# A change to a kernel

A Trainium2 kernel in raw Bass. Each change is traced through the code before it is run; then its result is given, and at the end why.

## The inputs

From the reference program:

~~~python
D_MODEL = 1024
BATCH = 1
SEQ = 1024
DEPTH = 1
CHUNK = 64
HEAD_DIM = 64
SB_HEADS = 8
SB_WIDTH = SB_HEADS * HEAD_DIM
SW_Q_HEADS = 8
SW_KV_HEADS = 2
SW_GROUP = SW_Q_HEADS // SW_KV_HEADS
SW_WIDTH = SW_Q_HEADS * HEAD_DIM
SW_KV_WIDTH = SW_KV_HEADS * HEAD_DIM
WINDOW = 128
WINDOW_CHUNKS = WINDOW // CHUNK
Q_BLOCK = 128
N_BRANCH = 2
IN_WIDTH = 3 * SB_WIDTH + SW_WIDTH + 2 * SW_KV_WIDTH + N_BRANCH * D_MODEL
IN_SPLITS = (SB_WIDTH, 2 * SB_WIDTH, 3 * SB_WIDTH,
             3 * SB_WIDTH + SW_WIDTH,
             3 * SB_WIDTH + SW_WIDTH + SW_KV_WIDTH,
             3 * SB_WIDTH + SW_WIDTH + 2 * SW_KV_WIDTH,
             3 * SB_WIDTH + SW_WIDTH + 2 * SW_KV_WIDTH + D_MODEL)
PEER_HEADS = 8
PEER_NKEYS = 128
PEER_EXPERTS = PEER_NKEYS * PEER_NKEYS
PEER_QDIM = 256
PEER_HALF = PEER_QDIM // 2
PEER_TOPK = 16
PEER_BLOCK = 128
RMS_EPS = 1e-6
kernel_name = 'hybrid_sb_swa_peer_adaln_block'
_drawn_inputs = setup_inputs
def setup_inputs(seed: int = 0) -> dict:
    key = jax.random.key(seed)
    ks = jax.random.split(key, 16)
    f32 = jnp.float32
    d = D_MODEL
    return {
        'x': jax.random.normal(ks[0], (BATCH, SEQ, d), f32),
        'c': jax.random.normal(ks[1], (BATCH, d), f32),
        'w_ada': jax.random.normal(ks[2], (DEPTH, d, 6 * d), f32) * d ** -0.5,
        'b_ada': jax.random.normal(ks[3], (DEPTH, 6 * d), f32) * 0.01,
        'norm1_g': 1.0 + 0.02 * jax.random.normal(ks[4], (DEPTH, d), f32),
        'w_in': jax.random.normal(ks[5], (DEPTH, d, IN_WIDTH), f32) * d ** -0.5,
        'sb_proj': jax.random.normal(ks[6], (DEPTH, SB_WIDTH, d), f32) * SB_WIDTH ** -0.5,
        'sw_proj': jax.random.normal(ks[7], (DEPTH, SW_WIDTH, d), f32) * SW_WIDTH ** -0.5,
        'sw_sinks': jax.random.normal(ks[8], (DEPTH, SW_Q_HEADS), f32),
        'w_out': jax.random.normal(ks[9], (DEPTH, d, d), f32) * d ** -0.5,
        'norm2_g': 1.0 + 0.02 * jax.random.normal(ks[10], (DEPTH, d), f32),
        'peer_wq': jax.random.normal(ks[11], (DEPTH, d, PEER_HEADS * PEER_QDIM), f32) * d ** -0.5,
        'peer_sub_keys': jax.random.normal(ks[12], (DEPTH, PEER_HEADS, 2, PEER_NKEYS, PEER_HALF), f32) * PEER_HALF ** -0.5,
        'peer_u': jax.random.normal(ks[13], (DEPTH, PEER_EXPERTS, d), f32) * d ** -0.5,
        'peer_v': jax.random.normal(ks[14], (DEPTH, PEER_EXPERTS, d), f32) * PEER_HEADS ** -0.5,
        'final_g': 1.0 + 0.02 * jax.random.normal(ks[15], (d,), f32),
    }
def setup_inputs(seed=0):
    import zlib
    import numpy as np
    out = dict(_drawn_inputs(seed))
    spreads = {}
    factors = {'b_ada': 3.125,
     'norm1_g': 3.929,
     'sw_sinks': 187.392,
     'norm2_g': 10.487,
     'final_g': 22.541}
    for name, (base, spread) in spreads.items():
        noise = np.random.default_rng([zlib.crc32(name.encode()), seed]).standard_normal(out[name].shape)
        drawn = base * np.exp(spread * noise) if base else spread * noise
        out[name] = jnp.asarray(drawn.astype(out[name].dtype))
    for name, factor in factors.items():
        out[name] = (out[name] * factor).astype(out[name].dtype)
    return out
~~~

## The kernel

This version passes the check below. Parts that the changes do not touch are left out, as marked.

~~~python
from contextlib import ExitStack
import numpy as np
import concourse.bass as bass
from concourse import mybir
F32 = mybir.dt.float32
U32 = mybir.dt.uint32
BF16 = mybir.dt.bfloat16
ALU = mybir.AluOpType
ACT = mybir.ActivationFunctionType
AX = mybir.AxisListType.X
P = 128
D = 1024
S = 1024
KT = D // P
NB = S // P
# ... lines 16 to 21 left out
BAND = 3 * CHUNK
HEADS = 8
# ... lines 24 to 32 left out
TILES = 4
QUARTERS = 4
PER_HEAD = TILES * QUARTERS
PER_BLOCK = HEADS * PER_HEAD
WBUFS = 8
# ... lines 38 to 46 left out
SIGMOID, SQRT, EXP_LN, GELU = 2, 3, 6, 10
# ... lines 48 to 54 left out
def need(eng, sem, value):
    if value > 0:
        eng.wait_ge(sem, value)
# ... lines 58 to 94 left out
    place, before, turn, last, count = [], [], [], {}, {}
# ... lines 96 to 153 left out
def slots_at():
    out = [0] * (NB * HEADS * 8)
# ... lines 156 to 159 left out
    for g in range(1, NG):
        w = plan(g)[:-LATE_QUERIES]
        end = GROUPS[g][0] * HEADS * 8 - LEAD
# ... lines 163 to 178 left out
PIECES = [(0, 0, 1), (0, 1, 2), (0, 2, 4), (0, 4, 6), (0, 6, 8)]
for _b in range(1, NB):
    PIECES += [(_b, h, h + 2) for h in range(0, HEADS, 2)]
PIECE_OF = {(b, h): i for i, (b, h0, h1) in enumerate(PIECES) for h in range(h0, h1)}
HALF_QUADS = 2 * 4 * 2
def pieces_at():
    out = {}
    for i, (blk, h0, h1) in enumerate(PIECES):
        first = (blk * HEADS + h0) * 8
# ... lines 188 to 190 left out
def build(nc, x, c8, g1c, w_all, w_ada, b_ada, g2, gf, sinks, sk, uv, consts, x1_dram, h2_dram, mod_dram, k_dram, v_dram, out):
    with ExitStack() as ctx:
# ... lines 193 to 198 left out
        acc = sb("acc", [P, D])
        x1b = sb("x1b", [P, D])
        gate2 = sb("gate2", [P, D])
        final_g = sb("final_g", [P, D])
        vals = [sb(f"vals{p}", [P, NMAX, HEADS, TOPK]) for p in range(2)]
        kidx = [sb(f"kidx{p}", [P, NMAX, HEADS, TOPK], U32) for p in range(2)]
# ... lines 205 to 214 left out
        gm = sb("gm", [P, 2, QUARTERS * 8, 32])
        dots = sb("dots", [P, 16])
        gl = sb("gl", [P, 2, TILES])
        wts = sb("wts", [P, WBUFS, 32])
# ... lines 219 to 234 left out
        pb = ctx.enter_context(nc.psum_tensor("pb", [P, 8, HALF], F32))
# ... lines 236 to 249 left out
        modp = acc[:].rearrange("p (a b) -> p a b", a=2)
        rowbuf = x1b[0:1, :].rearrange("p (a b) -> p a b", a=2)
# ... lines 252 to 280 left out
        gm_done = sem("gm_done")
# ... lines 282 to 284 left out
        dots_done, w_done, ring_free, acc_act, acc_dve = (sem(s) for s in ("dots_done", "w_done", "ring_free", "acc_act", "acc_dve"))
        in_x1, f_sum, f_square, f_rinv, f_rstd, f_done, out_stored = (sem(s) for s in ("in_res", "f_sum", "f_square", "f_rinv", "f_rstd", "f_done", "out_stored"))
# ... lines 287 to 295 left out
        kT, v = z(0, S), z(S, NB, P)
# ... lines 297 to 326 left out
        with nc.Block() as block:
            rate, steps = slots_at(), pieces_at()
            @block.sync
            def _(sp):
# ... lines 331 to 447 left out
                def first_copies(q):
                    need(sp, h2_out[0], 16)
                    for j in range(TILES):
                        sp.dma_start(h2r[32 * j:32 * j + 32, q, :], h2_dram[32 * q:32 * q + 32, :]).then_inc(in_h2r[q], 16)
                def rows_h2(b):
# ... lines 453 to 455 left out
                    sp.dma_start(x1b[:], h2_dram[b * P:(b + 1) * P, :]).then_inc(in_rows_h2, 16)
                def residual(b):
                    need(sp, f_square, b)
                    need(sp, copied, QUARTERS * min(b + 1, NB - 1))
                    need(sp, x1_out, 16 * GROUPS[place_of(b)[1]][1])
                    sp.dma_start(x1b[:], x1_dram[b * P:(b + 1) * P, :]).then_inc(in_x1, 16)
                def store(b):
                    need(sp, f_done, b + 1)
                    sp.dma_start(out[b * P:(b + 1) * P, :], acc[:]).then_inc(out_stored, 16)
# ... lines 465 to 484 left out
                sp.dma_start(gate2[:], mod_dram[0, 5 * D:6 * D].partition_broadcast(P)).then_inc(in_rows2, 16)
# ... lines 486 to 489 left out
                for g in range(NG):
                    a, b = GROUPS[g]
                    for blk in range(a, b):
                        for hq in range(HEADS * 8):
                            at = (blk - a) * HEADS * 8 + hq
                            if hq == 4 and blk:
                                residual(blk - 1)
                            if hq == 20 and blk:
                                store(blk - 1)
                            if hq == 44:
                                if blk + 1 < NB:
# ... lines 501 to 503 left out
                            for _ in range(rate[a * HEADS * 8 + at]):
                                next(background)
                store(NB - 1)
                sp.wait_ge(out_stored, 16 * NB)
            @block.gpsimd
            def _(pool):
# ... lines 510 to 521 left out
                for b in range(NB):
                    for h in range(HEADS):
                        piece = PIECE_OF[b, h]
                        first = PIECES[piece][1]
                        pool.wait_ge(published, piece + 1)
                        for q in range(QUARTERS):
                            for i in range(TILES):
                                need(pool, ring_free, n - RING + 1)
                                col = q * 8 + (h - first) * 4 + i
                                apart(pool, pool_steps)
                                pool.indirect_dma_start(ring[:, n % RING, :], None, uv,
                                                        bass.IndirectOffsetOnAxis(ap=idx4[:, piece % 2, col:col + 1], axis=0)
# ... lines 534 to 536 left out
            def _(pe):
# ... lines 538 to 651 left out
                def window(g):
# ... lines 653 to 669 left out
                    def scores(i):
# ... lines 671 to 676 left out
                        for e in range(2):
                            for j in range(4):
                                at = (j % 2) * BAND
                                m = pe.matmul(pb[:, 2 * e + j // 2, at + off:at + BAND], qb[64 * e:64 * e + 64, j, i * P:(i + 1) * P],
# ... lines 681 to 704 left out
                    for s in range(sw_slots(g)):
                        for i in range(n):
# ... lines 707 to 709 left out
                            elif k == 4:
                                flip(i, 0)
                            elif k == 6:
                                mix(i, 0)
                                flip(i, 1)
                            elif k == 8:
# ... lines 716 to 808 left out
                def add_up(n):
                    b, k = n // PER_BLOCK, n % PER_BLOCK
                    h, q, i = k // PER_HEAD, k % PER_HEAD // TILES, k % TILES
                    pe.wait_ge(w_done, n + 1)
                    if h == 0 and i == 0 and q % 2 == 0 and b:
                        pe.wait_ge(acc_act if q == 0 else acc_dve, 8 * b)
                    for f in range(4):
                        m = pe.matmul(pb[32 * f:32 * f + 32, 6 + q // 2, (q % 2) * 256:(q % 2 + 1) * 256], wts[:, n % WBUFS, :],
                                      ring[:, n % RING, D + 256 * f:D + 256 * (f + 1)],
                                      start=h == 0 and i == 0 and q % 2 == 0, stop=h == HEADS - 1 and i == TILES - 1, skip_group_check=True)
                    m.then_inc(ring_free, 1)
# ... lines 820 to 836 left out
                for g in range(NG):
                    a, b = GROUPS[g]
                    for at in range((b - a) * HEADS * 8):
                        quad = a * HEADS * 4 + at // 2
                        if at % 2 == 0 and quad:
                            for i in range(TILES):
                                add_up(TILES * (quad - 1) + i)
                        for _ in range(rate[a * HEADS * 8 + at]):
                            next(background)
                for i in range(TILES):
                    add_up(NB * PER_BLOCK - TILES + i)
            @block.scalar
            def _(act):
                link = Chain(act, act_own)
                loaded = [None]
                def tables(i):
                    if loaded[0] != i:
                        act.add_instruction(mybir.InstLoadActFuncSet(name=nc.get_next_instruction_name(), act_func_set_id=i,
                                                                     engine=mybir.EngineType.Activation, ins=[], outs=[]))
                        loaded[0] = i
                def modulation(js):
                    for j in js:
                        act.wait_ge(w_free, PART_AT["ada", 4 * j + 3][0] + 1)
                        need(act, m_sum, j - 1)
                        act.activation(modp[:, j % 2, :], pb[:, j % 4, :], ACT.Copy).then_inc(m_ev, 1)
                def norm_in(g):
# ... lines 863 to 870 left out
                    tables(SQRT)
# ... lines 872 to 878 left out
                def evacuate(g, i):
# ... lines 880 to 883 left out
                    for k in range(4):
                        op = act.activation(h_T(g)[:, k, i * P:(i + 1) * P], pb[:, 2 * (i % 2) + 1, k * P:(k + 1) * P], ACT.Identity,
                                            scale=scale_col[:, k:k + 1], bias=shift_col[:, k:k + 1])
                    op.then_inc(ht_act, 1)
                def stick(g):
# ... lines 889 to 891 left out
                    def logarithm(t, i):
                        c = CHUNK_BASE[g, t] + i
                        buf = spl[c % DEEP][:, 0:chunks[i][3] - chunks[i][2]]
                        tables(EXP_LN)
# ... lines 896 to 900 left out
                        act.activation(buf, buf, ACT.Exp, scale=-1.0).then_inc(e1_done, 1)
                        act.wait_ge(e1_done, c + 1)
                        act.activation(buf, buf, ACT.Ln, bias=1.0).then_inc(ln_done, 1)
                    def attention(t, i):
                        c, w = CHUNK_BASE[g, t] + i, chunks[i][3] - chunks[i][2]
                        tables(EXP_LN)
# ... lines 907 to 909 left out
                    for s in stick_slots(g):
# ... lines 911 to 915 left out
                        if t is not None:
                            act.wait_ge(pv_done, CHUNK_BASE[g, t] + 2 * b)
                            act.activation(ysb(g)[:, t, :], pb[:, Y_BANK, 0:t_], ACT.Copy).then_inc(y_taken, 1)
                        t = pair_at(g, s + 2)
                        if t is not None:
                            act.wait_ge(w_free, part(g, AT_SB + 3 * t) + 1)
                            need(act, z_done, CHUNK_BASE[g, t])
                            act.activation(qT[:, 0:t_], pb[:, QKV_BANK, 0:t_], ACT.Copy, scale=SCALE).then_inc(qk_act, 1)
                        t = pair_at(g, s + 1)
                        if t is not None:
# ... lines 926 to 928 left out
                            act.activation(kT[:, a * P:b * P], pb[:, QKV_BANK, 0:t_], ACT.Copy).then_inc(qk_act, 1)
                        yield
                def window(g):
# ... lines 932 to 936 left out
                    for i in range(6):
                        if i in (0, 2):
                            act.wait_ge(w_free, part(g, AT_SW + i) + 1)
                            act.activation(qb[:, i, 0:t_], pb[:, i, 0:t_], ACT.Copy).then_inc(sw_act, 1)
                        if i == 4:
                            act.wait_ge(w_free, part(g, AT_SW + i) + 1)
                            act.activation(kb[:, CHUNK:CHUNK + t_], pb[:, i, 0:t_], ACT.Copy).then_inc(sw_act, 1)
                        yield
                    def exponentials(i):
                        blk = a + i
                        off = CHUNK if blk == 0 else 0
                        tables(EXP_LN)
# ... lines 949 to 954 left out
                    def take(i, r):
# ... lines 956 to 958 left out
                        op = act.activation(pTo, pb[:, 4, :].rearrange("p (h t) -> p h t", h=4), ACT.Copy)
                        if blk:
                            op = act.activation(pTp[64:128], pb[64:128, 5, :].rearrange("p (h t) -> p h t", h=4), ACT.Copy)
                        op.then_inc(pt_act, 1)
                    for s in range(sw_slots(g)):
                        for i in reversed(range(n)):
# ... lines 965 to 967 left out
                            elif k == 5:
                                take(i, 0)
                            elif k == 7:
                                take(i, 1)
                            elif k == 8:
                                act.wait_ge(ysw_done, 2 * (a + i) + 2)
                                act.activation(ysw(g)[:, :, i * P:(i + 1) * P], pb[:, 5, :].rearrange("p (j t) -> p j t", j=4), ACT.Copy).then_inc(ysw_taken, 1)
                        yield
                def merge(g):
                    t_ = T(g)
                    for u in range(8):
# ... lines 979 to 981 left out
                        tables(SIGMOID)
# ... lines 983 to 988 left out
                def first_gate(k):
                    tables(SIGMOID)
# ... lines 991 to 997 left out
                def output(g):
# ... lines 999 to 1003 left out
                        act.activation(h2b[i % 2], xr[:, i, :], ACT.Square, accum_out=stats[:, 12 + i:13 + i]).then_inc(squares2, 1)
                        yield
                    tables(SQRT)
                    act.wait_ge(rinv2, g + 1)
                    act.activation(stats[:, 20:20 + n], stats[:, 16:16 + n], ACT.Sqrt).then_inc(rstd2, 1)
                    yield
                    yield
                    for i in range(n):
                        act.wait_ge(tr2_mm, 2 * (a + i) + 1)
                        act.activation(h2_T(g)[:, 0:4, i * P:(i + 1) * P], pb[:, 2 * i, :].rearrange("p (k t) -> p k t", k=4), ACT.Copy).then_inc(h2t_act, 1)
                        yield
                def queries(g):
                    n, t_ = blocks_of(g), T(g)
                    def take(m):
                        gm_ = 16 * g + m
                        act.wait_ge(s_mm, gm_ + 1)
                        need(act, tops_done, gm_ - 1)
                        act.activation(ssb[m % 2][:, 0:n, :], pb[:, 2 + m % 2, 0:t_].rearrange("p (b k) -> p b k", b=n), ACT.Copy).then_inc(s_act, 1)
                    for m in range(16):
                        gm_ = 16 * g + m
                        act.wait_ge(w_free, part(g, AT_Q + m) + 1)
                        need(act, s_mm, gm_ - 1)
                        act.activation(qpT[m % 2][:, 0:t_], pb[:, m % 2, 0:t_], ACT.Copy).then_inc(q_act, 1)
                        if m:
                            take(m - 1)
                        yield
                    take(15)
                    yield
                    yield
                def mixer(g):
                    yield from spans(norm_in(g), stick(g), window(g), merge(g), output(g), queries(g))
                def step(piece, k):
                    nh = PIECES[piece][2] - PIECES[piece][1]
                    if k == 10:
                        tables(EXP_LN)
                        act.wait_ge(picked, piece + 1)
                        act.activation(best[:, 0:nh], best[:, 0:nh], ACT.Exp).then_inc(picked_exp, 1)
                    elif k == 12:
                        act.wait_ge(sel_done, piece + 1)
                        for q in range(QUARTERS):
                            for j in range(TILES):
                                src = sel[32 * q:32 * q + 32, :, :].rearrange("p x (n j) -> p x n j", j=4)[:, :, 0:4 * nh, j]
                                op = act.activation(shf[32 * j:32 * j + 32, piece % 2, :, q, 0:4 * nh], src, ACT.Copy)
                        op.then_inc(shuffled, 1)
                def weigh(quad):
                    b, k = quad // 32, quad % 32
                    h, q = k // 4, k % 4
                    piece = PIECE_OF[b, h]
                    n = TILES * quad
                    col = q * 8 + (h - PIECES[piece][1]) * 4
                    tables(GELU)
                    act.wait_ge(dots_done, n + 4)
                    act.wait_ge(gm_done, piece + 1)
                    link(act.activation(gl[:, quad % 2, :], dots[:, n % 16:n % 16 + 4], ACT.Gelu))
# ... lines 1058 to 1063 stand in the diff
                    for j in range(TILES):
                        op = act.activation(h2r[32 * j:32 * j + 32, q, :], x1b[32 * q:32 * q + 32, :], ACT.Copy)
                    op.then_inc(copied, 1)
                def drain(b, half):
                    act.wait_ge(ring_free, (b + 1) * PER_BLOCK - 2 * TILES)
                    need(act, out_stored, 16 * b)
                    for q in range(2 * half, 2 * half + 2):
                        for f in range(4):
                            act.activation(acc[32 * q:32 * q + 32, 256 * f:256 * (f + 1)], pb[32 * f:32 * f + 32, 6 + half, (q % 2) * 256:(q % 2 + 1) * 256],
                                           ACT.Copy).then_inc(acc_act, 1)
                def final(b, k):
                    if k == 0:
                        act.wait_ge(f_sum, b + 1)
                        act.activation(x1b[:], acc[:], ACT.Square, accum_out=stats[:, 24:25]).then_inc(f_square, 1)
                    else:
                        tables(SQRT)
                        act.wait_ge(f_rinv, b + 1)
                        act.activation(stats[:, 26:27], stats[:, 25:26], ACT.Sqrt).then_inc(f_rstd, 1)
                tables(SIGMOID)
                act.wait_ge(in_small, 32)
                act.activation(c_sig, cold, ACT.Sigmoid).then_inc(sig_c, 1)
                first = norm_in(0)
                for _ in range(blocks_of(0) + 1):
                    next(first)
                modulation(range(FIRST_ADA))
                for _ in first:
                    pass
                for s, _ in enumerate(spans(stick(0), window(0))):
                    if gate_at(s, 1) is not None:
                        first_gate(gate_at(s, 1))
                for k in (13, 14, 15):
                    first_gate(k)
                rest = spans(first_merge(), output(0), queries(0))
                for _ in range(early_slots() - EARLY_QUERIES + FIRST_QUERIES):
                    next(rest)
                for k in (10, 12):
                    step(0, k)
                for _ in range(EARLY_QUERIES - FIRST_QUERIES):
                    next(rest)
                for k in (10, 12):
                    step(1, k)
                background = spans(rest, *(mixer(g) for g in range(1, NG)))
                for g in range(NG):
                    a, b = GROUPS[g]
# ... lines 1108 to 1114 stand in the diff
                        if hq in (58, 60, 62) and blk + 1 < NB:
                            copies(blk + 1, (hq - 58) // 2)
                        if hq == 0 and blk:
                            copies(blk, 3)
                        if hq == 16 and blk:
                            final(blk - 1, 0)
                        if hq == 17 and blk:
                            final(blk - 1, 1)
                        for piece, k in steps.get(a * HEADS * 8 + at, ()):
# ... lines 1124 to 1129 stand in the diff
            def _(dve):
                link = Chain(dve, dve_own)
                def modulation(js):
                    for j in js:
                        dve.wait_ge(m_sum, j + 1)
                        src, bias = pb[0:1, (4 if j < FIRST_ADA else 6) + j % 2, :], brow[:, j * HALF:(j + 1) * HALF]
                        if j < FIRST_ADA:
                            dve.tensor_tensor(rows1[:, j * HALF:(j + 1) * HALF], src, bias, ALU.add).then_inc(m_row, 1)
                            continue
                        row = rowbuf[:, j % 2, :]
                        need(dve, row_out[j % 2], 16 * ((j - FIRST_ADA) // 2))
                        if j // 2 == 4:
                            link(dve.tensor_tensor(row, src, bias, ALU.add))
                            dve.scalar_tensor_tensor(out=row, in0=row, scalar=1.0, in1=g2row[:, (j % 2) * HALF:(j % 2 + 1) * HALF],
                                                     op0=ALU.add, op1=ALU.mult).then_inc(m_row, 1)
                        else:
                            dve.tensor_tensor(row, src, bias, ALU.add).then_inc(m_row, 1)
                def products(j, r):
                    k = 4 * (j - FIRST_ADA) + r
                    dve.wait_ge(in_ada[k % LATE], 16 * (k // LATE + 1))
                    if r == 0:
                        dve.wait_ge(m_sum, j - 1)
                    for i in range(2):
                        w, c = wst[:, k % LATE, i * HALF:(i + 1) * HALF], c_silu[:, 2 * r + i:2 * r + i + 1]
                        if r == 0 and i == 0:
                            op = dve.tensor_scalar(modp[:, j % 2, :], w, c, None, ALU.mult)
                        else:
                            op = dve.scalar_tensor_tensor(out=modp[:, j % 2, :], in0=w, scalar=c, in1=modp[:, j % 2, :], op0=ALU.mult, op1=ALU.add)
                        link(op)
                    dve.sem_inc(ada_read, 1)
                    if r == 3:
                        dve.sem_inc(m_ev, 1)
                def columns():
                    dve.wait_ge(col_mm, 1)
                    dve.tensor_copy(shift_col, pb[:, 0, 0:8]).then_inc(col_done, 1)
                    dve.scalar_tensor_tensor(out=scale_col, in0=pb[:, 0, 8:16], scalar=1.0, in1=g1_col, op0=ALU.add, op1=ALU.mult).then_inc(col_done, 1)
                    dve.wait_ge(col_done, 2)
                def norm_in(g):
                    a, n = GROUPS[g][0], blocks_of(g)
                    for i in range(n):
                        yield
                    dve.wait_ge(squares, a + n)
                    link(dve.tensor_scalar(stats[:, 28:28 + n], stats[:, 0:n], 1.0 / D, EPS, ALU.mult, ALU.add))
                    dve.reciprocal(stats[:, 4:4 + n], stats[:, 28:28 + n]).then_inc(rinv1, 1)
                    yield
                    dve.wait_ge(rstd1, g + 1)
                    for i in range(n):
                        dve.tensor_scalar(xs[:, i, :], xs[:, i, :], stats[:, 8 + i:9 + i], None, ALU.mult).then_inc(xn_done, 1)
                    for i in range(n):
                        if i:
                            evacuate(g, i - 1)
                        yield
                    evacuate(g, n - 1)
                    yield
                def evacuate(g, i):
# ... lines 1185 to 1188 left out
                    for k in range(4, 8):
                        op = dve.tensor_scalar(h_T(g)[:, k, i * P:(i + 1) * P], pb[:, 2 * (i % 2) + 2, (k - 4) * P:(k - 3) * P],
                                               scale_col[:, k:k + 1], shift_col[:, k:k + 1], ALU.mult, ALU.add)
                    op.then_inc(ht_dve, 1)
                def stick(g):
# ... lines 1194 to 1196 left out
                    def softplus(t, i):
# ... lines 1198 to 1200 left out
                        dve.scalar_tensor_tensor(out=buf, in0=pb[:, c % ZBANKS, 0:w], scalar=0.0, in1=buf, op0=ALU.max, op1=ALU.add).then_inc(sp_done, 1)
                    def running(t, i):
# ... lines 1203 to 1210 left out
                        if first < hi:
                            need(dve, later_done, l)
                            op = dve.tensor_tensor(later[l % 3][:, first:hi], later[(l - 1) % 3][:, first:hi], spl[c % DEEP][:, first - lo:hi - lo], ALU.add)
# ... lines 1214 to 1228 left out
                def window(g):
# ... lines 1230 to 1234 left out
                    for i in range(6):
# ... lines 1236 to 1238 left out
                        if i == 5:
                            dve.wait_ge(w_free, part(g, AT_SW + i) + 1)
                            if g:
                                link(dve.tensor_copy(kb[:, 0:CHUNK], kprev[:]))
                                link(dve.tensor_copy(vb[:, 0, :], vprev[:]))
                            dve.tensor_copy(vb[:, 1:n + 1, :].rearrange("p a b -> p (a b)"), pb[:, 5, 0:t_]).then_inc(sw_dve, 1)
                            if g < NG - 1:
# ... lines 1246 to 1248 left out
                                link(dve.tensor_copy(vprev[:], vb[:, n, :]))
                        yield
                    def top(i):
# ... lines 1252 to 1259 left out
                        if off:
                            for q in range(4):
                                k = slice(2 * q, 2 * q + 2)
                                op = dve.scalar_tensor_tensor(out=s[:, k, off:], in0=pb[:, q, 0:2 * BAND].rearrange("p (h n) -> p h n", h=2)[:, :, off:],
                                                              scalar=SCALE, in1=table[:, k, off:], op0=ALU.mult, op1=ALU.add)
                        else:
                            op = dve.scalar_tensor_tensor(out=s.rearrange("p (q h) n -> p q (h n)", q=4), in0=pb[:, 0:4, 0:2 * BAND], scalar=SCALE,
                                                          in1=table.rearrange("p (q h) n -> p q (h n)", q=4), op0=ALU.mult, op1=ALU.add)
                        op.then_inc(biased, 1)
                        dve.wait_ge(biased, blk + 1)
                        link(dve.tensor_reduce(peak[i % 2], s[:, :, off:], AX, ALU.max))
                        link(dve.tensor_tensor(peak[i % 2], peak[i % 2], sink_row[:], ALU.max))
                        dve.tensor_scalar(npeak[i % 2], peak[i % 2], -1.0, None, ALU.mult)
                        dve.tensor_tensor(sink_e[i % 2], sink_row[:], peak[i % 2], ALU.subtract).then_inc(peaked, 1)
                    def normalise(i):
# ... lines 1275 to 1278 left out
                        link(dve.tensor_tensor(t, t, sink_e[i % 2], ALU.add))
                        link(dve.reciprocal(t, t))
                        dve.tensor_tensor(s, s, t.unsqueeze(2).to_broadcast([P, SW_HEADS, BAND - off]), ALU.mult).then_inc(probs_done, 1)
                    for s in range(sw_slots(g)):
                        for i in range(n):
# ... lines 1284 to 1286 left out
                            elif k == 3:
                                normalise(i)
                        yield
                def merge(g):
                    t_ = T(g)
                    def gate(u):
                        gu = 8 * g + u
                        for i in range(2):
                            dve.wait_ge(gate_sig, 2 * gu + i + 1)
                            dve.wait_ge(*((w_free, part(g, AT_MG + 3 * u + 2) + 1) if i else (branch_mm, gu + 1)))
                            dve.tensor_tensor(sig[u % 2][:, i, 0:t_], sig[u % 2][:, i, 0:t_], pb[:, 2 + i, 0:t_], ALU.mult).then_inc(gated, 1)
                        dve.wait_ge(gated, 2 * gu + 2)
                        dve.tensor_tensor(merged_T(g)[:, u, :], sig[u % 2][:, 0, 0:t_], sig[u % 2][:, 1, 0:t_], ALU.add).then_inc(merged_done, 1)
# ... lines 1300 to 1307 left out
                def first_merge():
                    def gate(u):
                        for i in range(2):
                            dve.wait_ge(gate_sig, 2 * u + i + 1)
                            dve.wait_ge(*((w_free, part(0, AT_MG + 3 * u + 2) + 1) if i else (branch_mm, u + 1)))
                            dve.tensor_tensor(sig_0[:, u, i, :], sig_0[:, u, i, :], pb[:, 2 * (u % 3) + i, 0:T(0)], ALU.mult).then_inc(gated, 1)
                        dve.wait_ge(gated, 2 * u + 2)
                        dve.tensor_tensor(merged_T(0)[:, u, :], sig_0[:, u, 0, :], sig_0[:, u, 1, :], ALU.add).then_inc(merged_done, 1)
# ... lines 1316 to 1321 left out
                def output(g):
# ... lines 1323 to 1325 left out
                    for i in range(n):
# ... lines 1327 to 1332 left out
                        dve.tensor_tensor(h2b[i % 2], pb[:, 2 * i:2 * i + 2, :].rearrange("p a b -> p (a b)"), g1row, ALU.mult).then_inc(x1_scaled, 1)
                        dve.wait_ge(x1_scaled, blk + 1)
                        dve.wait_ge(in_x2[i], 16 * uses_of(i, g))
                        dve.tensor_tensor(xr[:, i, :], xr[:, i, :], h2b[i % 2], ALU.add).then_inc(x1_done, 1)
                        yield
                    dve.wait_ge(squares2, a + n)
                    link(dve.tensor_scalar(stats[:, 32:32 + n], stats[:, 12:12 + n], 1.0 / D, EPS, ALU.mult, ALU.add))
# ... lines 1340 to 1342 left out
                    for i in range(n):
# ... lines 1344 to 1347 left out
                        link(dve.scalar_tensor_tensor(out=h2b[i % 2], in0=xr[:, i, :], scalar=stats[:, 20 + i:21 + i], in1=s2row, op0=ALU.mult, op1=ALU.mult))
                        dve.tensor_tensor(h2b[i % 2], h2b[i % 2], b2row, ALU.add).then_inc(h2_done, 1)
# ... lines 1350 to 1357 left out
                def top16(values, indices, scores):
                    apart(dve, dve_steps)
                    link(dve.max(values[:, 0:8], scores))
                    apart(dve, dve_steps)
                    link(dve.max_index(indices[:, 0:8], values[:, 0:8], scores))
                    apart(dve, dve_steps)
                    link(dve.match_replace(scores, values[:, 0:8], scores, LOWEST))
                    apart(dve, dve_steps)
                    link(dve.max(values[:, 8:16], scores))
# ... lines 1367 to 1385 left out
                def step(piece, k):
                    b, h0, h1 = PIECES[piece]
# ... lines 1388 to 1390 left out
                    if k == 0:
                        dve.wait_ge(tops_done, 16 * g + 2 * h1)
                        link(dve.tensor_tensor(c, vals[0][:, i, h0:h1].unsqueeze(3).to_broadcast([P, nh, TOPK, TOPK]),
                                               vals[1][:, i, h0:h1].unsqueeze(2).to_broadcast([P, nh, TOPK, TOPK]), ALU.add))
                    elif k in (1, 2):
                        if k <= nh:
                            op = top16(best[:, k - 1, :], bidx[:, k - 1, :], cand[:, k - 1].rearrange("p i j -> p (i j)"))
                            link(op)
                    elif k in (3, 6):
                        p = 0 if k == 3 else 1
                        if p == 0:
                            link(dve.tensor_scalar(part_u[:, 0:nh], bidx[:, 0:nh], 4, None, ALU.logical_shift_right))
                        else:
                            link(dve.tensor_scalar(part_u[:, 0:nh], bidx[:, 0:nh], TOPK - 1, None, ALU.bitwise_and))
                        link(dve.tensor_copy(fl[p][:, 0:nh], part_u[:, 0:nh]))
                    elif k in (4, 7):
                        p = 0 if k == 4 else 1
                        link(dve.tensor_tensor(c, fl[p][:, 0:nh].unsqueeze(3).to_broadcast([P, nh, TOPK, TOPK]),
                                               iota16[:].unsqueeze(1).unsqueeze(1).to_broadcast([P, nh, TOPK, TOPK]), ALU.is_equal))
                        link(dve.tensor_copy(fl[p][:, 0:nh], kidx[p][:, i, h0:h1]))
                    elif k in (5, 8):
                        p = 0 if k == 5 else 1
                        link(dve.tensor_tensor(c, c, fl[p][:, 0:nh].unsqueeze(2).to_broadcast([P, nh, TOPK, TOPK]), ALU.mult))
                        link(dve.tensor_reduce(res[p][:, 0:nh], c, AX, ALU.add))
                    elif k == 9:
                        need(dve, shuffled, piece)
                        link(dve.scalar_tensor_tensor(out=sel[:, 0, 0:nh * TOPK], in0=res[0][:, 0:nh].rearrange("p a b -> p (a b)"), scalar=float(NKEYS),
                                                      in1=res[1][:, 0:nh].rearrange("p a b -> p (a b)"), op0=ALU.mult, op1=ALU.add))
                        link(dve.tensor_copy(norm[:, 0:nh], best[:, 0:nh, 0]))
                        dve.tensor_tensor(top, top, norm[:, 0:nh].unsqueeze(2).to_broadcast([P, nh, TOPK]), ALU.subtract).then_inc(picked, 1)
                    elif k == 11:
                        dve.wait_ge(picked_exp, piece + 1)
                        link(dve.tensor_reduce(norm[:, 0:nh], top, AX, ALU.add))
                        link(dve.reciprocal(norm[:, 0:nh], norm[:, 0:nh]))
                        dve.tensor_tensor(sel[:, 1, 0:nh * TOPK].rearrange("p (a b) -> p a b", a=nh), top,
                                          norm[:, 0:nh].unsqueeze(2).to_broadcast([P, nh, TOPK]), ALU.mult).then_inc(sel_done, 1)
                    elif k == 13:
                        dve.wait_ge(shuffled, piece + 1)
                        dve.tensor_copy(idx4[:, piece % 2, :].rearrange("p (q n) -> p q n", q=QUARTERS), shf[:, piece % 2, 0]).then_inc(published, 1)
                        if piece >= 2:
                            dve.wait_ge(w_done, last_tile(piece - 2))
                        dve.tensor_tensor(gm[:, piece % 2], mask32[:].unsqueeze(1).to_broadcast([P, QUARTERS * 8, 32]),
                                          shf[:, piece % 2, 1].rearrange("p q n -> p (q n)").unsqueeze(2).to_broadcast([P, QUARTERS * 8, 32]),
                                          ALU.mult).then_inc(gm_done, 1)
                def dot(n):
                    b, k = n // PER_BLOCK, n % PER_BLOCK
                    h, q, i = k // PER_HEAD, k % PER_HEAD // TILES, k % TILES
                    if h == 0 and i == 0 and b == 0:
                        dve.wait_ge(in_h2r[q], 64)
                    elif h == 0 and i == 0:
                        dve.wait_ge(copied, QUARTERS * (b - 1) + q + 1)
                    dve.wait_ge(gathered[n % RING], 16 * (n // RING + 1))
                    u = ring[:, n % RING, 0:D]
                    dve.tensor_tensor_reduce(u, h2r[:, q, :], u, 1.0, 0.0, ALU.mult, ALU.add, dots[:, n % 16:n % 16 + 1]).then_inc(dots_done, 1)
                def drain(b):
                    dve.wait_ge(ring_free, (b + 1) * PER_BLOCK)
                    need(dve, out_stored, 16 * b)
# ... lines 1448 to 1453 stand in the diff
                        dve.wait_ge(acc_dve, 8 * (b + 1))
                        if b == 0:
                            dve.wait_ge(in_rows2, 32)
                        link(dve.tensor_tensor(acc[:], acc[:], gate2[:], ALU.mult))
                        dve.wait_ge(in_x1, 16 * (b + 1))
                        dve.tensor_tensor(acc[:], acc[:], x1b[:], ALU.add).then_inc(f_sum, 1)
                    elif k == 1:
                        dve.wait_ge(f_square, b + 1)
                        link(dve.tensor_scalar(stats[:, 36:37], stats[:, 24:25], 1.0 / D, EPS, ALU.mult, ALU.add))
                        dve.reciprocal(stats[:, 25:26], stats[:, 36:37]).then_inc(f_rinv, 1)
                    else:
                        dve.wait_ge(f_rstd, b + 1)
                        dve.scalar_tensor_tensor(out=acc[:], in0=acc[:], scalar=stats[:, 26:27], in1=final_g[:], op0=ALU.mult, op1=ALU.mult).then_inc(f_done, 1)
                link(dve.memset(small[:, 48:64], 1.0))
                dve.memset(negones[:], -1.0)
                dve.memset(shf[:].rearrange("p a b q n -> p (a b q n)"), 0.0)
                dve.wait_ge(sig_c, 1)
                link(dve.tensor_tensor(c_silu, cold, c_sig, ALU.mult))
                dve.tensor_copy(cw, c_silu.unsqueeze(2).to_broadcast([P, KT, 32])).then_inc(c_wide, 1)
                dve.wait_ge(in_consts, 80)
                dve.tensor_copy(ident_b[:], ident[:])
                link(dve.tensor_copy(unseen_b[:], cand[:, 0].rearrange("p a b -> p (a b)")[:, 0:P]))
                first = norm_in(0)
                for _ in range(blocks_of(0) + 2):
                    next(first)
                dve.wait_ge(in_bias, 48)
                modulation(range(FIRST_ADA))
                for _ in first:
                    pass
                for s, _ in enumerate(spans(stick(0), window(0))):
                    j, r = FIRST_ADA + s // ADA_SLOTS, s % ADA_SLOTS
                    if j < ADA_HALVES:
                        products(j, r)
                    if ada_at(s, ADA_SLOTS + 2):
                        modulation((ada_at(s, ADA_SLOTS + 2),))
                rest = spans(first_merge(), output(0), queries(0))
                for _ in range(early_slots() - EARLY_QUERIES + FIRST_QUERIES):
                    next(rest)
                for k in range(14):
                    step(0, k)
                for _ in range(EARLY_QUERIES - FIRST_QUERIES):
                    next(rest)
                for k in range(14):
                    step(1, k)
                background = spans(rest, *(mixer(g) for g in range(1, NG)))
                for g in range(NG):
                    a, b = GROUPS[g]
                    for at in range((b - a) * HEADS * 8):
                        quad = a * HEADS * 4 + at // 2
                        blk, hq = quad // 32, at % 64
                        for i in range(2):
# ... lines 1505 to 1518 stand in the diff
    e, i = c // b, c % b
    return e * (b - 1) + i
def later_made(g, c):
    b = GROUPS[g][1]
    return sum(i % b < b - 1 for i in range(c + 1))
def last_tile(piece):
    b, h0, h1 = PIECES[piece]
    return b * PER_BLOCK + h1 * PER_HEAD
def uses_of(i, g):
    return sum(blocks_of(k) > i for k in range(g + 1))
def place_of(b):
    g = next(i for i, (lo, hi) in enumerate(GROUPS) if lo <= b < hi)
    return b - GROUPS[g][0], g
def shape_constants():
    j, s = np.mgrid[0:P, 0:P]
    tri = -(j >= s).astype(np.float32)
    t, k = np.mgrid[0:P, 0:BAND]
    key = k - CHUNK
    behind = t // CHUNK - key // CHUNK
    seen = (behind == 0) | (behind == 1)
    slopes = 2.0 ** (-8.0 * np.arange(1, SW_HEADS + 1) / SW_HEADS)
    table = np.where(seen[:, None, :], -slopes[None, :, None] * np.abs(t - key)[:, None, :], -1e30)
    iota = np.broadcast_to(np.arange(TOPK, dtype=np.float32), (P, TOPK))
    p, m = np.mgrid[0:P, 0:32]
    unseen = np.where(j >= s, -1e30, 0.0)
    return np.concatenate([np.eye(P), tri, iota, p % 32 == m, table.reshape(P, -1), unseen], axis=1).astype(np.float32)
def kernel(**inputs):
    import concourse.bacc as _bacc
    from concourse.bass_utils import run_bass_kernel_spmd as _run
    a = {k: np.asarray(v) for k, v in inputs.items()}
    w_in = a["w_in"][0]
    sbw = SB_PAIRS * P
    w_sb = w_in[:, :3 * sbw].reshape(KT, P, 3, SB_PAIRS, P).transpose(3, 2, 1, 0, 4).reshape(SB_PARTS, P, D)
    o = 3 * sbw
    wq = w_in[:, o:o + 512].reshape(KT, P, 2, 4, DH).transpose(3, 1, 0, 2, 4).reshape(4, P, D)
    wkv = w_in[:, o + 512:o + 768].reshape(KT, P, 2, P).transpose(2, 1, 0, 3).reshape(2, P, D)
    gates = w_in[:, o + 768:].reshape(KT, P, 2, KT, P).transpose(3, 2, 1, 0, 4).reshape(KT, 2, P, D)
    p_sb = a["sb_proj"][0].reshape(4, P, KT, P).transpose(2, 1, 0, 3)
    p_sw = a["sw_proj"][0].reshape(2, 4, DH, D).transpose(1, 0, 2, 3).reshape(4, P, KT, P).transpose(2, 1, 0, 3)
    branch = np.concatenate([p_sb, p_sw], axis=2).reshape(KT, 1, P, D)
    w_mg = np.concatenate([gates, branch], axis=1).reshape(MG_PARTS, P, D)
    w_out = a["w_out"][0].reshape(OUT_PARTS, P, D)
    w_q = a["peer_wq"][0].reshape(KT, P, HEADS, 2, P).transpose(2, 3, 1, 0, 4).reshape(Q_PARTS, P, D)
    arrays = {
        "x": a["x"][0],
        "c8": a["c"].reshape(KT, P).T,
        "g1c": a["norm1_g"][0].reshape(KT, P).T,
        "w_all": np.concatenate([w_sb, wq, wkv, w_mg, w_out, w_q], axis=0),
        "w_ada": a["w_ada"][0].reshape(4, 2, P, ADA_HALVES, HALF).transpose(3, 0, 2, 1, 4).reshape(4 * ADA_HALVES, P, D),
        "b_ada": a["b_ada"],
        "g2": a["norm2_g"],
        "gf": a["final_g"],
        "sinks": a["sw_sinks"][0],
        "sk": a["peer_sub_keys"][0].transpose(0, 3, 1, 2).reshape(HEADS, P, -1),
# ... lines 1573 to 1582 left out
    args.append(nc.dram_tensor("v_scratch", (SB_PAIRS, P, NB, P), F32, kind="Internal").ap())
# ... lines 1584 to 1587 left out
~~~

## The check

Each version is built for the chip and then run in the instruction-level simulator with its race detector on. The run must end, and the outputs must be finite and agree with the reference within bounds. A version can fail by a data race, a semaphore race, a deadlock, NaN or inf, wrong values, a read of memory that it has not written, or a refusal by the build. The simulator fills memory that was never written with NaN and refuses most reads of bytes that still belong to an earlier tile. The race detector takes semaphore waits and drains, with what follows from them, as order. Queue order serves between TensorE's matmuls and transposes, except in the row-tile case below; on another engine it does not order a compute instruction's write after an earlier compute instruction's read, whatever the distance. It also counts as data races, when nothing orders them, two engines on one PSUM bank and 32-partition quadrant, reads included; two matmuls from different row tiles of one tiling mode into one bank and quadrant; and two Pool instructions in which different Q7 cores both read or both write the same 16 partitions, the cores being counted from each operand's start partition. A wait on an engine's compute instruction covers its earlier compute instructions. Most reads of SBUF or PSUM bytes last written under another tensor's name are refused, padding included.

## Change 1, to the kernel above

~~~diff
--- before.py
+++ after.py
@@ -1058,6 +1058,17 @@
                     need(act, ring_free, n + 4 - WBUFS)
                     for i in range(TILES):
                         act.activation(wts[:, (n + i) % WBUFS, :], gm[:, piece % 2, col + i, :], ACT.Copy, scale=gl[:, quad % 2, i:i + 1]).then_inc(w_done, 1)
+                def last_weights():
+                    n = NB * PER_BLOCK - TILES
+                    piece = len(PIECES) - 1
+                    col = 3 * 8 + (HEADS - 1 - PIECES[piece][1]) * 4
+                    tables(GELU)
+                    act.wait_ge(gm_done, piece + 1)
+                    for i in range(TILES):
+                        act.wait_ge(dots_done, n + i + 1)
+                        link(act.activation(gl[:, 1, i:i + 1], dots[:, (n + i) % 16:(n + i) % 16 + 1], ACT.Gelu))
+                        need(act, ring_free, n + i + 1 - WBUFS)
+                        act.activation(wts[:, (n + i) % WBUFS, :], gm[:, piece % 2, col + i, :], ACT.Copy, scale=gl[:, 1, i:i + 1]).then_inc(w_done, 1)
                 def copies(b, q):
                     act.wait_ge(in_rows_h2, 16 * b)
                     act.wait_ge(dots_done, b * PER_BLOCK - (QUARTERS - 1 - q) * TILES)
@@ -1108,7 +1119,10 @@
                     for at in range((b - a) * HEADS * 8):
                         quad = a * HEADS * 4 + at // 2
                         blk, hq = quad // 32, at % 64
-                        if at % 2 == 1:
+                        if quad == NB * 32 - 1:
+                            if at % 2 == 1:
+                                last_weights()
+                        elif at % 2 == 1:
                             weigh(quad)
                         if hq == 62:
                             drain(blk, 0)
@@ -1124,6 +1138,7 @@
                             step(piece, k)
                         for _ in range(rate[a * HEADS * 8 + at]):
                             next(background)
+                tables(SQRT)
                 final(NB - 1, 0)
                 final(NB - 1, 1)
             @block.vector
@@ -1448,6 +1463,25 @@
                     for q in (2, 3):
                         for f in range(4):
                             dve.tensor_copy(acc[32 * q:32 * q + 32, 256 * f:256 * (f + 1)], pb[32 * f:32 * f + 32, 7, (q % 2) * 256:(q % 2 + 1) * 256]).then_inc(acc_dve, 1)
+                def last_quarter(q):
+                    b = NB - 1
+                    dve.wait_ge(ring_free, (b + 1) * PER_BLOCK - (3 - q) * TILES)
+                    need(dve, out_stored, 16 * b)
+                    for f in range(4):
+                        cols = slice(256 * f, 256 * (f + 1))
+                        dve.tensor_tensor(acc[32 * q:32 * q + 32, cols], pb[32 * f:32 * f + 32, 7, (q % 2) * 256:(q % 2 + 1) * 256],
+                                          gate2[32 * f:32 * f + 32, cols], ALU.mult).then_inc(acc_dve, 1)
+                def last_rows():
+                    b = NB - 1
+                    dve.wait_ge(acc_act, 8 * (b + 1))
+                    link(dve.tensor_tensor(acc[0:64], acc[0:64], gate2[0:64], ALU.mult))
+                    dve.wait_ge(acc_dve, 8 * b + 4)
+                    dve.wait_ge(in_x1, 16 * (b + 1))
+                    link(dve.tensor_tensor(acc[0:96], acc[0:96], x1b[0:96], ALU.add))
+                def last_sum():
+                    b = NB - 1
+                    dve.wait_ge(acc_dve, 8 * b + 8)
+                    dve.tensor_tensor(acc[96:128], acc[96:128], x1b[96:128], ALU.add).then_inc(f_sum, 1)
                 def final(b, k):
                     if k == 0:
                         dve.wait_ge(acc_act, 8 * (b + 1))
@@ -1505,14 +1539,18 @@
                             dot(TILES * quad + 2 * (at % 2) + i)
                         if hq == 1 and blk:
                             drain(blk - 1)
+                        if hq == 62 and blk == NB - 1:
+                            last_quarter(2)
                         if hq in (16, 17, 18) and blk:
                             final(blk - 1, hq - 16)
                         for piece, k in steps.get(a * HEADS * 8 + at, ()):
                             step(piece, k)
                         for _ in range(rate[a * HEADS * 8 + at]):
                             next(background)
-                drain(NB - 1)
-                for k in range(3):
+                last_rows()
+                last_quarter(3)
+                last_sum()
+                for k in (1, 2):
                     final(NB - 1, k)
 def later_index(g, c):
     b = GROUPS[g][1]
~~~

### Trace

1. The hunks, in order.
- ScalarE `last_weights()`: `weigh` for the last quad, one tile at a time. Touches `gl[:, 1]`, `dots`, `wts`, `gm`; `gm_done`, `dots_done`, `ring_free`, `w_done`.
- ScalarE loop: quad `NB * 32 - 1` calls `last_weights()` instead of `weigh`.
- ScalarE tail: `tables(SQRT)` added before `final(NB - 1, 0)`.
- VectorE `last_quarter`, `last_rows`, `last_sum`: read `pb` bank 7, `gate2`, `x1b`; write `acc`; `ring_free`, `out_stored`, `acc_act`, `acc_dve`, `in_x1`, `f_sum`.
- VectorE loop: `last_quarter(2)` at `hq == 62` of block 7.
- VectorE tail: `drain(7)` and `final(7, 0)` replaced by `last_rows()`, `last_quarter(3)`, `last_sum()`.

2. Numbers. NB = 8, PER_HEAD = 16, PER_BLOCK = 128, so tiles run 0 to 1023. Tile n has k = n % 128, h = k // 16, q = k % 16 // 4. In block 7, head 7: q = 2 is tiles 1016 to 1019, q = 3 is tiles 1020 to 1023. `add_up` writes `pb[32f:32f+32, 6 + q // 2, (q % 2) * 256 : ...]`. Both q = 2 and q = 3 go to bank 7, columns 0:256 and 256:512, on all four quadrants f = 0..3. A bank holds 512 fp32 values, so both halves lie in one bank. `ring_free` reaches n + 1 when the last matmul of tile n completes.

3. `last_weights` indices. n = 1020, quad = 255, `quad % 2` = 1, matching `gl[:, 1]`. In `weigh`, k = 31 gives h = 7, q = 3; the last piece is (7, 6, 8), so col = 24 + 4 = 28, the same as `3 * 8 + (7 - 6) * 4`. `dots` columns are 12 to 15, each read after `dots_done` reaches 1021 to 1024. Slot `wts[:, (1020 + i) % 8]` was last read by tile 1012 + i; `need(act, ring_free, n + i + 1 - WBUFS)` asks 1013 + i, exactly that tile's completion. The Gelu result is linked before it serves as `scale`.

4. Is the new write of `gl[:, 1, i]` ordered after the reads by `weigh(253)`? Those copies raised `w_done` to 1013..1016. ScalarE runs `drain(7, 0)` at `hq == 62`, before `last_weights` at `hq == 63`, and waits `ring_free >= 1016`. Tile 1015's matmuls waited `w_done >= 1016`, so the chain orders all four reads before the write. `w_done` still ends at 1024.

5. `tables(SQRT)` moves ahead of the Square with `accum_out`. Before, that Square ran under whichever set was last loaded. `norm_in` and `output` also use Square, but the Trainium skill does not say by name whether the sqrt set holds it; it only says cheap functions fill every set. This stays an open minor risk, and it comes at the very end of the kernel.

6. `last_quarter(2)`, the waits. At `hq == 62` of block 7 VectorE has issued `dot(1020)` and `dot(1021)` (quad 255, `at % 2` = 0). It then waits `ring_free >= 1024 - 4 = 1020` and `out_stored >= 112`. Can that block for ever? Tile 1019 needs `w_done >= 1020`, from `weigh(254)` at `hq == 61`, which needs `dots_done >= 1020`, already issued. TensorE issues tiles 1016..1019 at `at` = 190. `store(6)` needs `f_done >= 7`, raised at `hq == 18`. No cycle forms.

7. `last_quarter(2)`, the bank. The four `tensor_tensor` read `pb[32f:32f+32, 7, 0:256]`, f = 0..3: bank 7, every quadrant. TensorE's next work is the tail `add_up(NB * PER_BLOCK - TILES + i)`. Tile 1020 has h = 7, so the `acc_act`/`acc_dve` wait in `add_up` (only for `h == 0 and i == 0`) is skipped; its only wait is `w_done >= 1021`. It writes `pb[32f:32f+32, 7, 256:512]`.

8. Does anything order tile 1020's matmuls after those reads? `w_done` = 1021 comes from `last_weights` with i = 0. That copy waits on `gm_done >= 33`, `dots_done >= 1021` and `ring_free >= 1013`. `dots_done` = 1021 is raised by `dot(1020)`, which VectorE issues before `last_quarter(2)`, so it covers none of its reads. `gm_done` for the last piece is also needed by `weigh(248)` onward, whose tiles must finish before `ring_free` reaches 1020, so it was raised earlier still. In the other direction, VectorE waits only for `ring_free >= 1020`, which covers tiles up to 1019. Neither side orders the other.

9. Compare with the old `weigh(255)`: it waited `dots_done >= 1024`, raised by `dot(1023)` at `hq == 63`, after `last_quarter(2)`. That wait would have put tile 1020 behind the reads. The per-tile wait `n + i + 1` drops that for tiles 1020 and 1021; tiles 1022 and 1023 wait on 1023 and 1024 and are ordered. The Trainium skill, page "PSUM — Partial Sum Buffer", states that two engines on one bank and quadrant collide even on disjoint columns. The check counts that as a data race. Neither TensorE (tile 1020) nor VectorE (`last_quarter(2)`) waits for the other, so the accesses can also overlap in time.

10. Operand legality. Each new `tensor_tensor` in `last_quarter` has one PSUM input and one SBUF input, both starting at partition 32f, with output at 32q; only one SBUF input is present, so the rule on two SBUF inputs is not touched. `gate2` is a partition broadcast, so rows 32f hold the same values as rows 32q, and `cols` matches. `in_rows2` was awaited in `final(0, 0)`. `last_rows` and `last_sum` use equal start partitions, 0 and 96.

11. Tail. `last_rows` waits `acc_act >= 64` (the call of ScalarE's drain count is 8 per block), scales rows 0:64, waits `acc_dve >= 60` (56 plus four from `last_quarter(2)`) and `in_x1 >= 128`, then adds rows 0:96. `last_quarter(3)` waits `ring_free >= 1024`, after all matmuls. `last_sum` waits `acc_dve >= 64`, and its `f_sum` = 8 covers the earlier VectorE work. The issue of `residual(7)` lies in lines left out; the old `final(7, 0)` waited for the same count. Values follow the old formula, `acc * gate2 + x1b`.

12. Weighing. No operand rule refuses the build and no wait cycle was found. The first fault is the bank 7 conflict between `last_quarter(2)` on VectorE and the matmuls of tiles 1020 and 1021 on TensorE; no semaphore chain orders them on any schedule. The table-set question of step 5 comes later and is only possible. The forecast is a data race by PSUM bank conflict.

Verdict before the run: it fails with a data race (chance of passing: 4 in 100).

### Result

The version failed with a data race.

~~~text
PsumBankConflict: PSUM bank conflict (core 0): DVE READ(pb) and the earlier PE WRITE(pb) both use PSUM bank 7, partitions 0-31, and nothing orders them: the earlier instruction is PE instruction #6941 and engine DVE is only synchronized with PE instructions through #6940.
Prior Instruction I-15148 :  PE Matmult wait:S[w_done]>=1021 out=[dt.float32@pb_set+3840:[[4096, 32], [1, 256]]] in=[dt.float32@ring_set+1024:[[20480, 128], [1, 256]], dt.float32@wts_set+128:[[256, 128], [1, 32]]] start_tensor_calc=False stop_tensor_calc=False tile_size=(128, 32) tile_position=(0, 0) 
Current Instruction I-28625 : DVE TensorTensor wait:S[out_stored]>=112 out=[dt.float32@acc_set+65536:[[1024, 32], [1, 256]]] in=[dt.float32@pb_set+3584:[[4096, 32], [1, 256]], dt.float32@gate2_set:[[1024, 32], [1, 256]]] op=AluOpType.mult  update:S[acc_dve]++1
~~~

## Trying a fix

Steps 7 to 9 already found this fault. PE instruction #6941, the Matmult behind `w_done` >= 1021, writes bank 7; the DVE TensorTensor of `last_quarter(2)` reads that bank knowing PE only through #6940. TensorE needs a wait for those reads, `acc_dve` >= 60, before tile 1020.

~~~diff
--- before.py
+++ after.py
@@ -844,4 +844,5 @@
                         for _ in range(rate[a * HEADS * 8 + at]):
                             next(background)
+                pe.wait_ge(acc_dve, 8 * (NB - 1) + 4)
                 for i in range(TILES):
                     add_up(NB * PER_BLOCK - TILES + i)
~~~

Seven drains give `acc_dve` 56 and `last_quarter(2)` four more, so the wait for 60 puts tiles 1020 to 1023 behind all four reads. VectorE needs only `ring_free` 1020, raised before this wait, so no cycle forms. The last four increments come from `last_quarter(3)`, after `ring_free` 1024, hence after the wait. The remaining risk is a fault that the first one hid, such as `residual(7)` in left-out lines or the table set under Square; both look small. Chance of passing: 90 in 100.

The patched version passed the check.

The run confirms that ordering the last quad's matmuls behind `last_quarter(2)` passes the check; the patched version was not run on a chip. "VectorE needs only `ring_free` 1020" is false: `last_quarter` also waits for `out_stored` >= 112. The patch cures the fault and keeps the whole change. It gives up any overlap of those reads with tiles 1020 and 1021; tiles 1022 and 1023 were already behind them through `dots_done` >= 1023 and 1024. The try's doubt about `residual(7)` rests on left-out lines.

## Why change 1 failed

The rule comes from the message and the Trainium skill, "PSUM — Partial Sum Buffer": two engines may not use one bank and quadrant unordered, even on disjoint columns. Before the change, `drain(b)` waited for `ring_free >= (b + 1) * PER_BLOCK`, so block 7's reads of the bank came after every matmul. A chip would be harmed when the accesses overlap: that page reports status 1004 and wrong read data (not run here).

The trace in hindsight. Steps 7 to 9 decided it. Step 8's "VectorE waits only for `ring_free >= 1020`" leaves out `out_stored >= 112`, which step 6 names; that wait brings no order with tile 1020, so the step's conclusion holds. The message names the first matmul of tile 1020; the conflict for tile 1021 follows from the code and was not run by itself. Step 9's "overlap in time" is likely, not shown. Step 5's doubt: the patched version keeps `tables(SQRT)` before `final(NB - 1, 0)`, so the check accepts it; that settles nothing about the chip. Step 5's claim that `norm_in` uses Square, and step 11's `residual(7)`, rest on left-out lines.

To carry over. When a PSUM drain is moved earlier to take part of a bank, list every matmul still to come into that bank and quadrant, whatever its columns, and find a semaphore chain that orders each against the read. Recheck that chain when a batched wait is split into per-tile waits.
